# A change to a kernel

A Trainium2 kernel in Tile. Each change is traced through the code before it is run; then its result is given, and at the end why.

## The inputs

From the reference program:

~~~python
D_MODEL = 1024
BATCH = 1
SEQ = 512
DEPTH = 1
HEAD_DIM = 64
FOX_HEADS = 8
NSA_HEADS = 8
NSA_KV_GROUPS = 2
NSA_REP = NSA_HEADS // NSA_KV_GROUPS
CMP_BLOCK = 32
CMP_STRIDE = 16
CMP_HIDDEN = 256
SLC_BLOCK = 64
SLC_TOPK = 16
WINDOW = 512
Q_BLOCK = 128
REL_BUCKETS = 32
REL_MAX_DIST = 128
D_FF = 4 * D_MODEL
RMS_EPS = 1e-6
NEG_INF = -1e30
FORCED_SCORE = 1e4
SCALE = HEAD_DIM ** -0.5
FOX_W = FOX_HEADS * HEAD_DIM
NSA_W = NSA_HEADS * HEAD_DIM
KV_W = NSA_KV_GROUPS * HEAD_DIM
IN_SPLITS = (FOX_W, FOX_W, FOX_W, FOX_HEADS,
             NSA_W, KV_W, KV_W, KV_W, KV_W, KV_W, KV_W, 3 * NSA_HEADS,
             D_MODEL, D_MODEL)
IN_WIDTH = sum(IN_SPLITS)
N_META = 16
BLOCK = 128
PAD = BLOCK - N_META
WINDOW_2 = 128
A_HEADS = 8
A_KV_HEADS = 2
A_HEAD_DIM = 64
B_HEADS = 8
B_HEAD_DIM = 64
B_Q_RANK = 256
B_KV_RANK = 128
IDX_HEADS = 4
IDX_DIM = 64
TOPK_MAX = 256
N_BUCKETS = 32
MAX_DISTANCE = 128
TOTAL_HEADS = A_HEADS + B_HEADS
EPS = 1e-6
NEG = -1e30
def setup_inputs(seed=0):
    out = dict(first_inputs(seed))
    for name, value in second_inputs(seed + 1).items():
        if name != "x":
            out[name + "_2"] = value
    return out
def setup_inputs(seed=0):
    import zlib
    import numpy as np
    out = dict(_drawn_inputs(seed))
    spreads = {}
    factors = {'cmp_pe_k': 4.62,
     'b_gates_2': 8.0,
     'q_norm_g_2': 8.0,
     'kv_norm_g_2': 4.542,
     'idx_k_ln_g_2': 4.916,
     'idx_k_ln_b_2': 8.0,
     'sinks_2': 29.869,
     'rel_bias_2': 2.739,
     'ffn_norm_g_2': 3.489}
    for name, (base, spread) in spreads.items():
        noise = np.random.default_rng([zlib.crc32(name.encode()), seed]).standard_normal(out[name].shape)
        drawn = base * np.exp(spread * noise) if base else spread * noise
        out[name] = jnp.asarray(drawn.astype(out[name].dtype))
    for name, factor in factors.items():
        out[name] = (out[name] * factor).astype(out[name].dtype)
    return out
~~~

## The kernel

This version passes the check below. Parts that the changes do not touch are left out, as marked.

~~~python
from contextlib import ExitStack
import numpy as np
import concourse.bass as bass
import concourse.tile as tile
from concourse import mybir
F32 = mybir.dt.float32
F32R = mybir.dt.float32r
BF16 = mybir.dt.bfloat16
AF = mybir.ActivationFunctionType
OP = mybir.AluOpType
AX = mybir.AxisListType
PSUM = bass.MemoryType.PSUM
DRAM = bass.MemoryType.DRAM
P = 128
T = 512
D = 1024
KD = 8
# ... lines 18 to 23 stand in the diff
PTS = 384
PTW = 3 * PTS + T
F2_GROUPS = [8, 8, 6]
UKV, UQ = 6, 8
W_UB, W_ASC, W_UA = 656, 1008, 384
# ... lines 29 to 70 left out
ORDER = panel_order()
# ... lines 72 to 101 left out
    for n, src in (("brf", "w_br_fox"), ("brn", "w_br_nsa"), ("2bra", "w_branch_a_2"), ("2brb", "w_branch_b_2")):
# ... lines 103 to 147 left out
def vec_array(a):
    v = np.zeros((P, NPV), np.float32)
    def put(n, x):
# ... lines 151 to 171 left out
def shape_consts():
# ... lines 173 to 182 left out
    ident = np.eye(P, dtype=np.float32)
# ... lines 184 to 201 left out
class Core:
    def __init__(self, prog, nc):
        self.nc = nc
        self.vector, self.scalar = Engine(prog, nc.vector, "v"), Engine(prog, nc.scalar, "a")
# ... lines 206 to 212 stand in the diff
    tkp = 5, 5, 5, 0
    rsb = 0.3
    hop, rel, dl, dw = 0.23, 0.3, 1.0, 2.0
# ... lines 216 to 226 left out
        self.ev, self.open, self.end = [], {}, {}
        self.sq, self.promised = {}, set()
        self.rings, self.reads, self.left, self.seen = {}, {}, {}, set()
    def nm(self, s):
        self.cnt += 1
        return "%s_%d" % (s, self.cnt)
    def u(self, dt=F32, shape=(P, T), name="u"):
        return self.upool.tile(list(shape), dt, name=self.nm(name), tag="u", bufs=self.nu)
    def v(self, dt=F32, shape=(P, T), name="v"):
        return self.vpool.tile(list(shape), dt, name=self.nm(name), tag="v", bufs=self.nv)
    def kk(self, dt=F32):
        return self.kpool.tile([P, TK], dt, name=self.nm("kk"), tag="kk", bufs=self.nk)
    def tmp(self, dt=F32, shape=(P, T)):
# ... lines 240 to 248 left out
        return self.tpool.tile(list(shape), dt, name=self.nm("tmp"), tag="tmp", bufs=self.ntmp)
# ... lines 250 to 252 left out
    def small(self, shape, dt=F32, bufs=8):
        n = int(np.prod(shape[1:]))
        return self.cpool.tile(list(shape), dt, name=self.nm("sm"), tag="sm%d" % n, bufs=bufs)
    def ps(self, tag, steps=1):
# ... lines 257 to 261 left out
        t = self.pp.tile([P, T], F32, name=self.nm("ps" + tag), tag=tag, bufs=self.psb[tag])
# ... lines 263 to 271 left out
    def dma(self, dst, src, q=None):
# ... lines 273 to 277 left out
    def pv(self, n, k=0, w=1, rows=P):
        o = PV[n][0] + k
        return self.pvt[:rows, o:o + w]
# ... lines 281 to 283 left out
        ps = [x.tensor.name for x in aps if x.space == PSUM]
# ... lines 285 to 326 left out
        if label in self.promised:
# ... lines 328 to 331 left out
        self.ev.append(dict(t=self.time() + at, seq=self.cnt, label=label, steps=list(steps), after=after, prio=prio,
                            open=True, new=True))
# ... lines 334 to 491 left out
        def s1():
            for h, l, o in parts:
                nc.scalar.copy(h, raw[:, o:o + h.free_size()])
        def s2():
            for h, l, o in parts:
                self.lo(l, raw[:, o:o + h.free_size()], h)
# ... lines 498 to 502 left out
    def w_split_to(self, i):
        nc = self.nc
        while self.wsplit <= min(i, NPAN - 1):
            n = self.wsplit
            self.w_load_to(n)
            nm = ORDER[n]
# ... lines 509 to 513 left out
                hi = self.wpool.tile([P, 1024], F32R, name=self.nm("wh"), tag="wh", bufs=self.nwh)
                lo = self.wpool.tile([P, 1024], F32R, name=self.nm("wl"), tag="wl", bufs=self.nwh)
                def s1(hi=hi, raw=raw, w=w):
                    nc.scalar.copy(hi[:, 0:w], raw[:, 0:w])
                def s2(hi=hi, lo=lo, raw=raw, w=w, n=n):
                    e = nc.gpsimd if self.on_pool(n) else nc.vector
                    e.tensor_sub(lo[:, 0:w], raw[:, 0:w], hi[:, 0:w].bitcast(F32))
# ... lines 521 to 523 left out
    def w_get(self, name):
# ... lines 525 to 535 left out
    def hi(self, dst, src):
        self.nc.scalar.copy(dst, src)
    def lo(self, dst, src, hi):
        self.nc.vector.tensor_sub(dst, src, hi.bitcast(F32))
    def split(self, dst, src):
        self.hi(dst[0], src)
        self.lo(dst[1], src, dst[0])
    def mms(self, out, a, b, start, stop):
        self.nc.tensor.matmul(out, a, b, start=start, stop=stop, skip_group_check=True)
    def mm3(self, ps, ah, al, bh, bl, start, stop):
# ... lines 546 to 559 stand in the diff
                    self.ensure(x[2])
# ... lines 561 to 573 stand in the diff
        st = {}
        def s1():
            st["m"] = tmp()[0:rows, 0:w]
            nc.vector.tensor_scalar(st["m"], ps(), 1.0 / n, EPS, op0=OP.mult, op1=OP.add)
        def s2():
            nc.scalar.activation(out(), st["m"], AF.Ln)
            nc.scalar.activation(out(), out(), AF.Exp, scale=-0.5)
        def s3():
            m, y, a = st["m"], out(), tmp()[0:rows, 0:w]
            nc.vector.tensor_mul(a, y, y)
            nc.vector.scalar_tensor_tensor(a, a, -0.5, m, op0=OP.mult, op1=OP.mult)
            nc.vector.scalar_tensor_tensor(y, a, 1.5, y, op0=OP.add, op1=OP.mult)
# ... lines 586 to 588 left out
    def colsum(self, src, w=T):
        ps = self.ps("t")
        self.nc.tensor.matmul(ps[:, 0:w], self.ones, src, start=True, stop=True)
        return ps[:, 0:w]
    def norm(self, label, n, tiles, out, evac=None, w=T):
        self.promise(*tiles, again=True)
        st = self.sq[n] = {}
        r = {}
        def s0():
            r["ps"] = self.ps("t")[:, 0:w]
            self.nc.tensor.matmul(r["ps"], self.ones, st["sum"], start=True, stop=False)
        def s1():
            self.nc.tensor.matmul(r["ps"], self.ones, st["last"], start=False, stop=True)
        self.chain((label, "sum"), s0, after=tuple(tiles[:-1]) + (("sq", n),))
        steps = [lambda: evac(r["ps"])] if evac else self.rstd_steps(lambda: r["ps"], w, D, out=out)
        self.chain(label, s1, *steps, after=((label, "sum"), tiles[-1], ("sql", n)))
    def sq_chain(self, n, k, src, scale=None, pool=None):
        nc = self.nc
        st = self.sq[n]
# ... lines 608 to 627 left out
        def s1():
            nc.scalar.activation(dst[0], src, AF.Copy, scale=g)
        def s2():
            nc.vector.scalar_tensor_tensor(dst[1], src, g, dst[0][:].bitcast(F32), op0=OP.mult, op1=OP.subtract)
        return [s1, s2]
    def dump(self, name, src, k=None):
# ... lines 634 to 658 left out
    def scaled(self, ps, scale=None, R=None, rows=P):
        nc = self.nc
        t = self.tmp()
        R = self.R if R is None else R
# ... lines 663 to 667 left out
    def q_tile(self, label, scale, ps, put, fox=None):
        nc = self.nc
        st = {}
        def s1():
            st["t"] = self.scaled(ps, scale)
# ... lines 673 to 678 left out
        def s3():
            t = st["t"]
            res = []
            for hh in range(2):
# ... lines 683 to 686 left out
                if fox is not None:
                    qx = self.v(F32R, (68, T), name="qx")
                    self.dma(qx[0:64], qs[b:b + 64])
                    self.c_rows(label, qx, 2 * fox + hh, 2)
                res.append((qs, qx))
            put(res)
# ... lines 693 to 703 stand in the diff
                nc.tensor.transpose(pt[:, P * b:P * b + P], st["t"][:, P * b:P * b + P], self.ident)
            st["pt"] = pt[:].rearrange("p (b c) -> p b c", b=4)
        def s3():
            st["v"] = [self.v(F32R, (P, 4, P), name="vt") for _ in range(2)]
            for hh, vt in enumerate(st["v"]):
                self.hi(vt[:, :, 0:64], st["pt"][:, :, 64 * hh:64 * hh + 64])
        def s4():
# ... lines 711 to 717 stand in the diff
            self.q_tile("fq%d" % p, 0.125, ps, lambda r: self.fq.__setitem__(p, r), fox=p)
        def ev_k(j, ps):
            st = {}
            def s1():
                st["t"] = self.scaled(ps)
            def s2():
                st["k"] = [(self.v(F32R, name="ks"), self.v(F32R, (68, T), name="kl")) for _ in range(2)]
                for hh, (ks, kl) in enumerate(st["k"]):
# ... lines 726 to 739 left out
        ev, name = proj[n]
        return (name, self.dense(name, self.X, KD, ev, **k))
    def fl_evac(self, j, ps):
        nc = self.nc
        st = {}
        def s1():
            st["t"] = self.scaled(ps, rows=32)
            st["tri"] = self.v(name="tri")
            nc.scalar.dma_start(st["tri"], self.I["tri"])
# ... lines 749 to 770 left out
        def s4():
# ... lines 772 to 775 left out
        def s5():
# ... lines 777 to 789 left out
            def s1():
                st["t"] = self.scaled(ps)
# ... lines 792 to 801 left out
    def cmp_blk(self, c, kt2, out):
        nc = self.nc
        label = "blk" + c
# ... lines 805 to 815 left out
            def s2(st=st):
                st["h"] = self.v(F32R, name="blkh")
                self.hi(st["h"][:], st["f"][:])
            def s3(half=half, st=st):
                l = self.v(F32R, name="blkl")
                self.lo(l[:], st["f"][:], st["h"][:])
                out[half] = ((st["h"][:].rearrange("p (a m) -> p a m", a=8), l[:].rearrange("p (a m) -> p a m", a=8)))
            self.chain(label, s1, s2, s3, after=(c + "c",))
    def cmp_part(self, c, q, blk, acc):
        nc = self.nc
        self.ensure("blk" + c)
        wh, wl = self.w_get("w1%s%d" % (c, q))
        ps = self.ps("d")
# ... lines 829 to 841 left out
    def cmp_mlp(self, c, acc):
        nc = self.nc
        st = {}
        label = "mlp" + c
        wh, wl = self.w2[c]
# ... lines 847 to 852 left out
        def s2():
            nc.vector.tensor_mul(st["h"], st["e"], acc[c])
        def s3():
            pt = st["pt"] = self.ps("t")
            for k in range(2):
                nc.tensor.transpose(pt[:, 64 * k:64 * k + 64], st["h"][:, P * k:P * k + P], self.ident[0:64, 0:64])
# ... lines 859 to 889 left out
        self.chain(label, s1, s2, s3, f[0], f[1], f[2], after=((label, 3),))
# ... lines 891 to 894 left out
            def s1():
                st["t"] = self.scaled(ps)
            def s2():
                st["k"] = [(self.v(F32R, name="ks"), self.v(F32R, name="kl")) for _ in range(2)]
                for g, (ks, kl) in enumerate(st["k"]):
                    self.hi(ks[64 * g:64 * g + 64], st["t"][64 * g:64 * g + 64])
# ... lines 901 to 914 left out
    def gate(self, name, dst, m, mul=None, bias=None, pool=None):
# ... lines 916 to 923 left out
            def s2():
                nc.scalar.activation(st["t"], st["t"], AF.Exp, scale=-1.0, bias=0.0 if bias is None else bias)
            def s3():
                nc.scalar.activation(st["t"], st["t"], AF.Ln, bias=self.one)
# ... lines 928 to 939 left out
        return [self.apool.tile([P, PTW], F32R, name=self.nm("pt"), tag="pt%d" % x, bufs=1) for x in range(2)]
# ... lines 941 to 944 left out
                u["P"] = self.apool.tile([P, 1280], F32, name=self.nm("P"), tag="P", bufs=2)
# ... lines 946 to 953 left out
            def s3():
                nc.vector.reciprocal(l, l)
                if u.get("gate") is not None:
                    nc.vector.tensor_mul(l, l, u["gate"][:, i:i + 1])
# ... lines 958 to 965 left out
                u["pt"] = self.pt_tiles()
# ... lines 967 to 971 left out
                nc.tensor.transpose(pt[:, P * j:P * j + P], u["P"][:, o:o + P], self.ident)
# ... lines 973 to 979 left out
        hi, lo = u["pt"]
# ... lines 981 to 993 left out
    def o_done(self, h, store, label, do_split=True):
        p, hh = divmod(h, 2)
        def go(po):
            st = {}
            def s1():
                st["t"] = self.tmp()
                self.nc.scalar.copy(st["t"][0:64], po[64:128])
# ... lines 1001 to 1006 left out
            def s3():
                st["h"] = self.u(F32R, name="oh")
                self.hi(st["h"][:], self.opair[:])
# ... lines 1010 to 1013 left out
            steps = [s1, s2]
# ... lines 1015 to 1020 left out
        return tuple((label, h) for h in range(8))
# ... lines 1022 to 1024 left out
            def s1(p=p, st=st):
                st["h"] = self.u(F32R, name="oh")
                self.hi(st["h"][:], src[p][:])
            def s2(p=p, st=st):
                l = self.u(F32R, name="ol")
                self.lo(l[:], src[p][:], st["h"][:])
                dst[p] = (st["h"], l)
            self.chain(label, s1, s2)
    def cmp_bias(self):
        nc = self.nc
        self.cb = []
        for g in range(2):
# ... lines 1037 to 1040 left out
            def s0(g=g, bt=bt):
# ... lines 1042 to 1045 left out
            def s1(bt=bt, st=st):
                pb = st["p"] = self.ps("t")
                for i in range(4):
                    nc.tensor.transpose(pb[:, P * i:P * i + P], bt[:, P * i:P * i + P], self.ident)
            def s2(t=t, st=st):
                x = st["p"][:, 31:32]
                src = bass.AP(tensor=x.tensor, offset=x.offset, ap=[list(x.ap[0]), [32, 16], [-1, 32]])
                nc.scalar.copy(t[:].rearrange("p (a c) -> p a c", a=16), src)
            self.chain("cb", s0, s1, s2, after=("vad",))
    def bias_rows(self, label, oh, dst, rows, col, spans):
        nc = self.nc
        steps = []
# ... lines 1058 to 1064 left out
                    st["ps"] = ps = self.ps("s")
# ... lines 1066 to 1068 left out
                def s2(w=w, d=do + o - so, st=st):
                    nc.scalar.copy(dst[0:rows, d:d + w], st["ps"][0:rows, 0:w])
# ... lines 1071 to 1073 left out
    def cmp_unit(self, g):
# ... lines 1075 to 1077 left out
        st = {}
        label = ("pc", g)
        def s0():
            pss = st["ps"] = [self.ps("s"), self.ps("s")]
# ... lines 1082 to 1094 left out
                nc.vector.tensor_add(v[0], st["ps"][e][:, 0:256].rearrange("p (i a c) -> p i a c", i=4, a=2), v[1])
# ... lines 1096 to 1099 left out
        def s2():
            nc.scalar.activation(st["s"], st["s"], AF.Exp)
# ... lines 1102 to 1112 left out
        def s4():
            pt = st["pt"] = self.ps("t", 2)
            for i in range(4):
                nc.tensor.transpose(pt[:, P * i:P * i + P], st["s"][:, P * i:P * i + P], self.ident)
        def s5():
# ... lines 1118 to 1123 left out
        after = ("mlpk", "cb", "nq%d" % (2 * g), "nq%d" % (2 * g + 1))
        self.promise(*after)
        self.chain(label, s0, s1, s2, s3, s4, s5, s6, after=after)
    def block1_attention(self):
        nc, tc = self.nc, self.tc
        mm = nc.tensor.matmul
        with ExitStack() as c1:
            self.vpool = c1.enter_context(tc.tile_pool(name="v1", bufs=1))
            self.apool = c1.enter_context(tc.tile_pool(name="a1", bufs=1))
            self.nv = self.nv1
            self.pk = self.pk0
            self.x_load()
            tb = self.v(shape=(33, 24), name="tb")
            self.tb = [self.v(F32R, (33, 24), name="tb") for _ in range(2)]
            nc.vector.memset(tb[32:33], 1.0)
# ... lines 1139 to 1146 stand in the diff
                self.dma(t, self.I["oh"][:, T * k:T * k + T])
                oh.append(t)
            self.bias_rows("va", oh, va, 8, 0, ((0, W_UB, W_ASC),))
            self.bias_rows("v1", oh, v1, 8, 0, ((0, 0, 640),))
            self.bias_rows("v2", oh, v2, 16, 8, ((0, 0, W_UB), (W_UB, W_UB + W_ASC, W_UA)))
            self.kch = self.apool.tile([P, 64], F32R, name="kch")
            self.kcl = self.apool.tile([P, 64], F32R, name="kcl")
            self.vc = self.apool.tile([P, 2, 4, P], F32R, name="vc")
# ... lines 1155 to 1169 left out
            wh, wl = (self.v(F32R, name="w2") for _ in range(2))
# ... lines 1171 to 1207 left out
                    def s1():
                        ga[2 * m + j] = self.u(name="mga")
                        nc.scalar.copy(ga[2 * m + j], ps)
# ... lines 1211 to 1271 left out
            def s1():
                st["t"] = self.tmp()
                nc.vector.tensor_mul(st["t"], gb[k], ps)
                nc.vector.tensor_add(st["t"], st["t"], ga[k])
            def s2():
                st["h"] = self.u(F32R, name="mgh")
                self.hi(st["h"][:], st["t"][:])
            def s3():
                l = self.u(F32R, name="mgl")
                self.lo(l[:], st["t"][:], st["h"][:])
                self.merged[k] = (st["h"], l, ("mg", k))
            self.chain(("mg", k), s1, s2, s3, after=labels(k))
        yield from self.dense(name, x, 4, ev, sub=2)
# ... lines 1285 to 1298 left out
    def ffn1(self, x, after, last):
        nc = self.nc
        acc, hid = {}, {}
        def ev_a(n):
            def ev(j, ps):
                st = {}
                def s1():
                    st["r"] = self.tmp()
                    nc.scalar.activation(st["r"], ps, AF.Relu)
                def s2():
                    nc.vector.tensor_mul(st["r"], st["r"], st["r"])
                def s3():
                    st["h"] = self.v(F32R, name="hh")
                    self.hi(st["h"][:], st["r"][:])
                def s4():
# ... lines 1314 to 1318 left out
        def ev_b(m, g):
            def ev(j, ps):
                def s0():
                    acc[m] = self.v(name="acc")
                    nc.scalar.copy(acc[m], ps)
                def s1():
                    nc.vector.tensor_add(acc[m], acc[m], ps)
                def s2(src=None):
                    nc.vector.tensor_mul(acc[m], acc[m] if src is None else src, self.R2)
                    nc.vector.tensor_add(x[m], x[m], acc[m])
                steps, after_l = [[s0], [s1], [s1, s2], [lambda: s2(ps)] + (after(m) if g == 3 else [])][g], (("acc", m, g - 1),)
# ... lines 1330 to 1336 left out
        for g in range(4):
            self.stream([("a", self.dense("fa%d" % (8 * g + i), self.Xk, KD, ev_a(8 * g + i))) for i in range(8)])
            self.finish()
            if g == 0:
                self.chain("R2", lambda: nc.vector.tensor_mul(self.R2, self.R, self.R), after=("R",))
            if g == 3:
                last()
            self.stream([("b", self.dense("fb%d_%d" % (m, g), hx(g), 8, ev_b(m, g))) for m in range(8)])
            self.finish()
    def w_out(self, pre, x, after):
        nc = self.nc
        def ev(m):
            def go(j, ps):
                self.chain(("X", m), lambda: nc.vector.tensor_add(x[m], x[m], ps), *after(m))
# ... lines 1351 to 1358 stand in the diff
            for n, scale in sts:
                self.sq_chain(n, m, src, scale)
        return [a, b, sq]
    def x_load(self):
# ... lines 1363 to 1372 left out
        self.R = self.rkeep.tile([P, T], F32, name="Ra", tag="R", bufs=2)
        self.norm("R", 0, self.xl, lambda: self.R[:])
        for k in range(8):
            self.chain(("X", k), *self.x_steps(self.XD, k, x[k], self.pv("g_attn", k), [(0, None)], self.u),
                       at=3.0 + 1.0 * k)
    def dense_pair(self, names, evacs, Ms):
# ... lines 1379 to 1382 left out
        for j in range(KD + self.lag):
            for i, k in enumerate((j, j - self.lag)):
                if 0 <= k < KD:
                    self.ensure(("w", n + i))
                    x = self.Xk(k)
                    wh, wl = self.whl[n + i]
# ... lines 1389 to 1396 left out
    def block1(self):
        nc, tc = self.nc, self.tc
        self.XD, self.X, self.merged = {}, self.Xk, {}
        self.xl = tuple(("X", k) for k in range(8))
        self.block1_attention()
        with ExitStack() as c:
            self.vpool = c.enter_context(tc.tile_pool(name="vf1", bufs=1))
            self.pk = self.pk2
            self.nv = self.nvf
# ... lines 1406 to 1410 left out
            self.XD = {}
            self.R = self.rkeep.tile([P, T], F32, name="Rb", tag="R", bufs=2)
# ... lines 1413 to 1427 stand in the diff
                           after=("pb", "R1"))
            def s2():
                t = st["t"] = self.tmp()
                nc.vector.tensor_mul(t, N["R1"], N["R1"])
                nc.vector.tensor_mul(t, t, N["R"])
            def s3():
                nc.vector.tensor_mul(N["R"], N["R"], N["R1"])
            def resid(m):
                nc.vector.scalar_tensor_tensor(x[m], x[m], self.pv("g_final", m), N["R1"], op0=OP.mult, op1=OP.mult)
# ... lines 1437 to 1500 stand in the diff
                st["r"] = self.small([P, 5])
            def s4():
                nc.vector.tensor_tensor(st["k3"], st["k3"], st["r"][:].unsqueeze(2).to_broadcast([P, 5, 64]),
                                        op=OP.mult)
            def s5():
                k3 = st["k3"]
                p1, p2 = st["p"] = self.ps("t"), self.ps("t")
                for b in range(4):
                    nc.tensor.transpose(p1[0:64, P * b:P * b + P], k3[:, b], self.ident)
                nc.tensor.transpose(p2[0:64, 0:NMETA], k3[0:NMETA, 4], self.ident[0:NMETA, 0:NMETA])
            def s6():
                p1, p2 = st["p"]
                f = st["f"] = self.kk()
                g, b = self.pv("lng", rows=64), self.pv("lnb", rows=64)
                nc.vector.tensor_scalar(f[0:64, 0:NMETA], p2[0:64, 0:NMETA], g, b, op0=OP.mult, op1=OP.add)
                nc.vector.tensor_scalar(f[0:64, NMETA:TK], p1[0:64], g, b, op0=OP.mult, op1=OP.add)
            def s7():
                self.stack_k("ik", st["f"], 0, self.ik)
            self.chain("ik", s1, s2, s3,
# ... lines 1520 to 1526 stand in the diff
        st = {}
        def s1():
            st["k"] = ks, kl = self.kk(F32R), self.kk(F32R)
            self.hi(ks[b:b + 64], f[b:b + 64])
        def s2():
            ks, kl = st["k"]
            self.lo(kl[b:b + 64], f[b:b + 64], ks[b:b + 64])
            self.dma(ks[o:o + 64], ks[b:b + 64])
# ... lines 1535 to 1574 stand in the diff
            def s4():
                st["sq"], st["r"] = self.kk(), self.kk()
                nc.scalar.activation(st["sq"], st["f"], AF.Square)
            def s5():
                rs["a"] = self.colsum(st["sq"][:, 0:T], T)
                rs["b"] = self.colsum(st["sq"][:, T:TK], NMETA)
            def s6():
                nc.vector.scalar_tensor_tensor(st["f"], st["f"], self.pv("kvn"), st["r"], op0=OP.mult, op1=OP.mult)
            def s7():
                h = st["h"] = self.kk(F32R)
                self.hi(h[:], st["f"][:])
                f = st["f"]
                pt = st["pt"] = self.ps("t")
                for b in range(4):
                    nc.tensor.transpose(pt[:, P * b:P * b + P], f[:, NMETA + P * b:NMETA + P * b + P], self.ident)
                p2 = st["p2"] = self.ps("t")
                nc.tensor.transpose(p2[0:NMETA, 0:P], f[:, 0:NMETA], self.ident)
            def s8():
                l = self.kk(F32R)
                self.lo(l[:], st["f"][:], st["h"][:])
                self.ckT = (st["h"], l)
                h, l = self.mpool.tile([P, 4, P], F32R, name="ckh"), self.mpool.tile([P, 4, P], F32R, name="ckl")
# ... lines 1597 to 1607 stand in the diff
            st = {}
            dst = (self.v(F32R, name="bqh"), self.v(F32R, name="bql"))
            self.bq[k] = (dst[0], dst[1], ("bq", k))
            def s1():
                st["t"] = self.scaled(ps)
            def s2():
                nc.scalar.activation(dst[0], st["t"], AF.Copy, scale=self.pv("qn", k))
                s = st["s"] = self.v(name="bsq")
                nc.scalar.activation(s, st["t"], AF.Square)
            def s3():
                nc.vector.scalar_tensor_tensor(dst[1], st["t"], self.pv("qn", k), dst[0][:].bitcast(F32),
# ... lines 1619 to 1624 left out
            def s4():
# ... lines 1626 to 1635 left out
            def s1():
                st["t"] = self.scaled(ps, 0.125, self.Rq)
            def s2():
                st["h"] = self.u(F32R, name="qh")
                self.hi(st["h"][:], st["t"][:])
            def s3():
                l = self.u(F32R, name="ql")
                self.lo(l[:], st["t"][:], st["h"][:])
                self.qq[m] = (st["h"], l)
# ... lines 1645 to 1651 left out
        src = raw[:, T:2 * T].rearrange("p (h d) -> p h d", h=8)
# ... lines 1653 to 1675 left out
                def s1(ps=ps, n=n, st=st):
                    st["r"] = self.tmp()
                    nc.scalar.activation(st["r"][:, 0:n], ps[:, 0:n], AF.Relu)
# ... lines 1679 to 1700 left out
    def topk(self, i):
# ... lines 1702 to 1714 left out
        steps = [one] * 16 + [last] if i else [one] * 2 + [last_low]
        self.chain(("tk", i), *steps, after=(("sc", i), ("tk", i - 1)), prio=self.tkp[i])
    AOFF = [0, 144, 400, 656]
    def unA_S(self, c):
        def go(u):
# ... lines 1720 to 1724 left out
                u["P"] = self.apool.tile([P, 1344], F32, name=self.nm("P"), tag="P", bufs=2)
# ... lines 1726 to 1728 left out
            nm, l, Pt = u["m"], u["l"], u["P"]
# ... lines 1730 to 1742 left out
                def s1(d=d, w=w, p=p, i=i):
                    self.softmax_piece(d, self.back(wa[:, 0:w]), p, nm[:, i:i + 1], self.nsink[:, h:h + 1])
                def s2(p=p, i=i):
                    self.exp_piece(p, nm[:, i:i + 1], l[:, i:i + 1])
# ... lines 1747 to 1749 left out
                def s3():
                    nc.scalar.activation(es, nm, AF.Exp, bias=self.pv("sink", h))
# ... lines 1752 to 1766 left out
                u["pt"] = [t[:, 0:1024].rearrange("p (j q) -> p j q", j=4) for t in self.pt_tiles()]
# ... lines 1768 to 1785 left out
                def s1():
                    self.hi(h, src)
                    self.hi(mh[0:NMETA, 0:P], ms)
                def s2():
                    self.lo(l, src, h)
                    self.lo(ml[0:NMETA, 0:P], ms, mh[0:NMETA, 0:P])
# ... lines 1792 to 1798 left out
        hi, lo = u["pt"]
        mh, ml = self.amt
# ... lines 1801 to 1816 left out
        ps = self.ps("d", 2)
        self.mm3(ps, self.uk[0][b:b + 64, s], self.uk[1][b:b + 64, s], qh[b:b + 64], ql[b:b + 64], True, True)
        hi, lo = self.v(F32R, name="qah"), self.v(F32R, name="qal")
# ... lines 1820 to 1824 left out
    def unB_S(self, i):
        def go(u):
# ... lines 1827 to 1830 left out
                u["P"] = self.apool.tile([P, 1344], F32, name=self.nm("P"), tag="P", bufs=2)
                u["m"], u["l"] = self.small([P, 5]), self.small([P, 4])
            nm, l, Pt = u["m"], u["l"], u["P"]
# ... lines 1834 to 1849 left out
                def s1(c=c, d=d, bo=bo, m=m, mo=mo):
                    self.softmax_piece(d, self.back(u["w"][:, TK - bo - m:TK - bo]), Pt[:, mo:mo + m], nm[:, i + c:i + c + 1],
                                       3e38 if c == 0 else nm[:, i:i + 1])
# ... lines 1853 to 1855 left out
            def s2():
                self.exp_piece(p, nm[:, i + n - 1:i + n], l[:, i:i + 1])
            def s3():
                nc.vector.reciprocal(l[:, i:i + 1], l[:, i:i + 1])
# ... lines 1860 to 1866 left out
                u["pt"] = self.pt_tiles()
# ... lines 1868 to 1888 left out
        hi, lo = u["pt"]
# ... lines 1890 to 1902 left out
        ps = self.ps("d", 2)
# ... lines 1904 to 1910 left out
    def block2_attention(self):
        nc, tc = self.nc, self.tc
        with ExitStack() as c:
            self.vpool = c.enter_context(tc.tile_pool(name="v2", bufs=1))
            self.apool = c.enter_context(tc.tile_pool(name="a2", bufs=1))
            self.kpool = c.enter_context(tc.tile_pool(name="k2", bufs=1))
            self.mpool = c.enter_context(tc.tile_pool(name="m2", bufs=1))
# ... lines 1918 to 1920 left out
            self.nbg = self.mpool.tile([P, 16], F32, name="nbg")
            nc.vector.tensor_scalar_mul(self.nbg, self.pv("bga", 0, 16), -1.0)
            self.iw = self.mpool.tile([P, 4, 4], F32, name="iw")
            self.avm = self.mpool.tile([P, 2, P], F32R, name="avm")
            self.amt = (self.mpool.tile([P, T], F32R, name="amth"), self.mpool.tile([P, T], F32R, name="amtl"))
            self.cm = tuple(self.mpool.tile([P, P], F32R, name="cm" + x) for x in "hl")
            for x in (self.avm,) + self.amt + self.cm:
                nc.gpsimd.memset(x[:].bitcast(F32), 0.0)
            self.mk = self.mpool.tile([P, 1344], BF16, name="mk")
            self.sct = self.mpool.tile([P, 1344], F32, name="sct")
            self.identb = self.mpool.tile([P, P], BF16, name="identb")
# ... lines 1932 to 1938 stand in the diff
                def ev(j, ps):
                    k = 2 * m + j
                    self.chain(("bra", k), lambda: nc.vector.tensor_mul(ga[k], ga[k], ps), after=("2ga%d" % k,))
                yield from self.dense("2bra%d" % m, [oa[k] for k in range(4)], 4, ev, sub=2)
            def gate(c, m, dst):
                k = m + (8 if c == "b" else 0)
                n = "2g%s%d" % (c, m)
                return (n, self.gate(n, dst, m, bias=self.nbg[:, k:k + 1], pool=self.v if k > 13 else self.u))
# ... lines 1947 to 1984 left out
    def ffn2(self, x, after, last):
# ... lines 1986 to 1989 left out
                def s1():
                    gt[n] = self.v(name="gt")
                    nc.vector.tensor_mul(gt[n], ps, self.R)
                def s2():
                    nc.scalar.activation(gt[n], gt[n], AF.Silu)
# ... lines 1995 to 1999 left out
                def s1():
                    nc.vector.tensor_mul(gt[n], gt[n], ps)
                def s2():
                    st["h"] = self.v(F32R, name="hh")
                    self.hi(st["h"][:], gt[n][:])
# ... lines 2005 to 2010 left out
        def ev_d(m, g):
            def ev(j, ps):
                def s0():
                    acc[m] = self.v(name="acc")
                    nc.scalar.copy(acc[m], ps)
                def s1():
                    nc.vector.tensor_add(acc[m], acc[m], ps)
                def s2():
                    nc.vector.tensor_mul(acc[m], acc[m], self.R)
                    nc.vector.tensor_add(x[m], x[m], acc[m])
# ... lines 2021 to 2034 left out
            def s2():
                nc.vector.tensor_mul(acc[m][:, cs], ps, self.R[:, cs])
                nc.vector.tensor_add(x[m][:, cs], x[m][:, cs], acc[m][:, cs])
# ... lines 2038 to 2061 left out
    def block2(self):
        nc, tc = self.nc, self.tc
        self.block2_attention()
        with ExitStack() as c:
# ... lines 2066 to 2076 left out
            N, H = {}, T // 2
# ... lines 2078 to 2080 left out
                def s1():
                    nc.vector.tensor_mul(t[:, 0:H], x[m][:, cs], N["R"][:, cs])
                    nc.vector.tensor_mul(t[:, H:T], x[m + 1][:, cs], N["R"][:, cs])
                def s2():
                    nc.sync.dma_start(self.out[P * m:P * m + 2 * P, cs].rearrange("(j p) c -> p j c", j=2),
                                      t[:].rearrange("p (j c) -> p j c", j=2))
                self.chain("out", s1, s2, after=(("Rd", hb), ("xg", m, hb), ("xg", m + 1, hb)))
            def norms():
                R = N["R"] = self.rkeep.tile([P, T], F32, name="Rd", tag="R", bufs=2)
# ... lines 2090 to 2104 left out
    def build(self):
        nc, tc, ctx = self.nc, self.tc, self.ctx
        self.cpool = ctx.enter_context(tc.tile_pool(name="const", bufs=1))
        self.rkeep = ctx.enter_context(tc.tile_pool(name="rkeep", bufs=1))
# ... lines 2109 to 2112 left out
        self.pp = ctx.enter_context(tc.tile_pool(name="ps", bufs=1, space=PSUM))
# ... lines 2114 to 2117 left out
        self.cst, self.mw, self.ident = cst, cst[:, 0:T], cst[:, T:T + P]
        self.ones = self.cpool.tile([P, P], F32, name="ones")
# ... lines 2120 to 2166 left out
~~~

## The check

Each version is built for the chip and then run in the instruction-level simulator with its race detector on. The run must end, and the outputs must be finite and agree with the reference within bounds. A version can fail by a data race, a semaphore race, a deadlock, NaN or inf, wrong values, a read of memory that it has not written, or a refusal by the build. The simulator fills memory that was never written with NaN and refuses most reads of bytes that still belong to an earlier tile. Tile gives a tile its slot at its first write; tiles of one tag take their slots in the order in which the code first writes them, while other ready work may be reordered; a deadlock over slots is found when the kernel is built.

## Change 1, to the kernel above

~~~diff
--- before.py
+++ after.py
@@ -18,6 +18,7 @@
 DH = 64
 NMETA = 16
 TK = T + NMETA
+HT = TK // 2
 NEG = -1e30
 EPS = 1e-6
 NF2 = 22
@@ -206,7 +207,7 @@
         self.gpsimd, self.tensor = Engine(prog, nc.gpsimd, "p"), Engine(prog, nc.tensor, "t")
         self.sync = Engine(prog, nc.sync, "s")
 class Prog:
-    nu, nv1, nv2, nvf, nk = 34, 25, 10, 42, 7
+    nu, nv1, nv2, nvf, nk = 34, 25, 10, 41, 7
     nwr, nwh, ntmp, la = 3, 3, 4, 3
     psb = {"d": 3, "s": 2, "t": 2, "o": 1}
     early = 0.7
@@ -546,14 +547,13 @@
         self.mms(ps, ah, bh, start, False)
         self.mms(ps, ah, bl, False, False)
         self.mms(ps, al, bh, False, stop)
-    def dense(self, name, X, nk, evac, M=P, sub=1, meta=False, steps=1, tag="d"):
+    def dense(self, name, X, nk, evac, M=P, sub=1, steps=1, tag="d"):
         whl = None
         for j in range(sub):
             if whl is None:
                 whl = self.w_get(name)
             wh, wl = whl
             ps = self.ps(tag, steps)
-            pm = self.ps("s") if meta else None
             for k in range(nk):
                 x = X[k] if not callable(X) else X(k)
                 if len(x) > 2:
@@ -561,13 +561,29 @@
                 o = (j * nk + k) * M
                 a, b = wh[:, o:o + M], wl[:, o:o + M]
                 self.mm3(ps[0:M], a, b, x[0], x[1], k == 0, k == nk - 1)
-                if meta:
-                    self.mm3(pm[0:NMETA, 0:M], self.mh[:, k], self.ml[:, k], a, b, k == 0, k == nk - 1)
                 yield
-            if meta:
-                evac(j, ps, pm)
-            else:
-                evac(j, ps)
+            evac(j, ps)
+    def dense_meta(self, name, evac, M=P, tag="d"):
+        wh, wl = self.w_get(name)
+        ps = self.ps(tag), self.ps("s")
+        for k in range(KD):
+            self.X(k)
+            xh, xl = self.XM[k]
+            a, b = wh[:, k * M:k * M + M], wl[:, k * M:k * M + M]
+            for n, (w, x) in enumerate(((a, xh), (a, xl), (b, xh))):
+                for e in range(2):
+                    self.mms(ps[e][0:M, 0:HT], w, x[:, HT * e:HT * e + HT], k == 0 and n == 0, k == KD - 1 and n == 2)
+            yield
+        evac(ps)
+    def scaled_meta(self, dst, ps, rows=P, M=NMETA):
+        nc = self.nc
+        R, w = self.Rf, HT - M
+        nc.vector.tensor_mul(dst[0:rows, 0:w], ps[0][0:rows, M:HT], R[0:rows, M:HT])
+        nc.vector.tensor_mul(dst[0:rows, w:w + HT], ps[1][0:rows, 0:HT], R[0:rows, HT:TK])
+        if M:
+            m = self.small([P, M])
+            nc.vector.tensor_mul(m[0:rows], ps[0][0:rows, 0:M], R[0:rows, 0:M])
+            return m
     def rstd_steps(self, ps, w, n, rows=P, out=None, tmp=None):
         nc = self.nc
         tmp = tmp or self.tmp
@@ -693,11 +709,15 @@
         self.chain(label, s1, s2, s3, after=("R",))
     def c_rows(self, label, t, h, r):
         self.chain(label, lambda: self.dma(t[64:68], self.cscr[h, r:r + 4]), after=("fl",))
-    def v_tile(self, label, ps, put):
+    def v_tile(self, label, ps, put, meta=None):
         nc = self.nc
         st = {}
         def s1():
-            st["t"] = self.scaled(ps)
+            if meta is None:
+                st["t"] = self.scaled(ps)
+            else:
+                st["t"] = self.tmp()
+                st["m"] = self.scaled_meta(st["t"], ps)
         def s2():
             pt = self.ps("t", 2)
             for b in range(4):
@@ -711,7 +731,14 @@
             for hh, vt in enumerate(st["v"]):
                 self.lo(vt[:, :, 64:128], st["pt"][:, :, 64 * hh:64 * hh + 64], vt[:, :, 0:64])
             put(st["v"])
-        self.chain(label, s1, s2, s3, s4, after=("R",))
+        def m1():
+            st["pm"] = self.ps("t")
+            nc.tensor.transpose(st["pm"][0:NMETA, 0:P], st["m"], self.ident)
+        def m2():
+            src = st["pm"][0:NMETA, 0:P].rearrange("p (g d) -> p g d", g=2)
+            self.split((meta[0:NMETA, :, 0:64], meta[0:NMETA, :, 64:128]), src)
+        self.chain(label, s1, s2, s3, s4, *([] if meta is None else [m1, m2]),
+                   after=("R",) if meta is None else ("R", "meta"))
     def fox_proj(self, p):
         nc = self.nc
         def ev_q(j, ps):
@@ -1139,8 +1166,8 @@
             nc.sync.dma_start(tb[0:32], self.I["tbl"])
             self.chain("tb", lambda: self.hi(self.tb[0][:], tb[:]), lambda: self.lo(self.tb[1][:], tb[:], self.tb[0][:]),
                        at=18.0, prio=4)
-            v1 = self.apool.tile([8, 640], F32, name="v1")
             va, v2 = (self.apool.tile([P, PTW], F32, name="row", tag="pt%d" % x, bufs=1) for x in range(2))
+            v1 = va[0:8, W_ASC:W_ASC + 640]
             oh = []
             for k in range(4):
                 t = self.v(F32R, shape=(33, T), name="oh")
@@ -1351,8 +1378,16 @@
             return go
         self.stream([("wo", self.dense(pre + "%d" % m, self.merged_x, 8, ev(m))) for m in range(8)])
         self.finish()
-    def x_steps(self, X, m, src, g, sts, pool):
-        hi, lo = pool(F32R, name="xh"), pool(F32R, name="xl")
+    def x_steps(self, X, m, src, g, sts, pool, meta=False):
+        if meta:
+            hi, lo = self.XM[m] = pool(F32R, (P, TK), name="xh"), pool(F32R, (P, TK), name="xl")
+            def c(hi=hi, lo=lo):
+                self.hi(hi[:, 0:NMETA], self.mt[:, m])
+                self.nc.gpsimd.tensor_sub(lo[:, 0:NMETA], self.mt[:, m], hi[:, 0:NMETA].bitcast(F32))
+            self.chain(("xm", m), c, after=("mt",), prio=3)
+            hi, lo = hi[:, NMETA:TK], lo[:, NMETA:TK]
+        else:
+            hi, lo = pool(F32R, name="xh"), pool(F32R, name="xl")
         X[m] = (hi, lo)
         a, b = self.xg((hi, lo), src, g)
         def sq():
@@ -1413,15 +1448,17 @@
             self.R2 = self.v(name="R2")
             self.norm("R", 0, self.xl, lambda: self.R[:])
             self.w_out("wo", x, lambda m: self.x_steps(self.XD, m, x[m], self.pv("g_mlp", m), [(0, None)], self.v))
-            X2 = {}
-            gg = self.v(shape=(P, 8), name="gg")
+            X2, self.XM = {}, {}
+            gg = self.small([P, 8])
             nc.vector.tensor_mul(gg, self.pv("g_final", 0, 8), self.pv("g2", 0, 8))
             x2 = tuple(("x", k) for k in range(8))
             N = {}
             st = {}
             def norms():
                 N["R1"] = self.rkeep.tile([P, T], F32, name="R1", tag="R", bufs=2)
-                N["R"] = self.rkeep.tile([P, T], F32, name="Rt", tag="R", bufs=2)
+                self.Rf = self.rkeep.tile([P, TK], F32, name="Rt", tag="R", bufs=2)
+                N["R"] = self.Rf[:, NMETA:TK]
+                self.meta_prep(self.Rf)
                 self.norm("R1", 0, x2, lambda: N["R1"][:])
                 self.norm("pb", 1, x2, None, evac=lambda ps: nc.scalar.copy(N["R"], ps))
                 self.chain("Rt", s2, *self.rstd_steps(lambda: st["t"][:], T, D, out=lambda: N["R"][:]), s3,
@@ -1437,64 +1474,57 @@
                 nc.sync.dma_start(self.xscr[m], x[m])
                 self.dump("x1", x[m][:], m)
             self.ffn1(x, lambda m: self.x_steps(X2, m, x[m], gg[:, m:m + 1],
-                                                [(0, None), (1, self.pv("g_final", m))], self.u), norms)
+                                                [(0, None), (1, self.pv("g_final", m))], self.u, True), norms)
             self.ensure(*x2)
             self.R = N["R"]
             self.chain("R", lambda: None, after=("Rt",))
             for m in range(8):
                 self.chain("resid", lambda m=m: resid(m), after=("R1",), prio=7)
-            self.X = lambda k: (self.ensure(("x", k)), X2[k])[1]
-    def meta_prep(self):
-        nc = self.nc
-        mt = self.v(shape=(P, 8, NMETA))
+            self.X = lambda k: (self.ensure(("x", k), ("xm", k)), X2[k])[1]
+    def meta_prep(self, R):
+        nc = self.nc
+        mt, self.mt = self.v(shape=(P, 8, NMETA), name="mt"), self.v(shape=(P, 8, NMETA), name="mt")
         nc.sync.dma_start(mt, self.I["metaT"])
-        self.mh = self.mpool.tile([P, 8, NMETA], F32R, name="mh")
-        self.ml = self.mpool.tile([P, 8, NMETA], F32R, name="ml")
-        t = self.v(shape=(P, 8, NMETA))
-        self.rm = self.mpool.tile([P, 1], F32, name="rm")
         st = {}
         def s0():
-            nc.vector.tensor_tensor(t, mt, self.pv("g2", 0, 8).unsqueeze(2).to_broadcast([P, 8, NMETA]), op=OP.mult)
-        def s0a():
-            self.hi(self.mh[:], t[:])
+            nc.vector.tensor_tensor(self.mt, mt, self.pv("g2", 0, 8).unsqueeze(2).to_broadcast([P, 8, NMETA]),
+                                    op=OP.mult)
             nc.scalar.activation(mt, mt, AF.Square)
-        def s0b():
-            self.lo(self.ml[:], t[:], self.mh[:])
         def s1():
             st["ps"] = ps = self.ps("t")
             for k in range(8):
-                nc.tensor.matmul(ps[0:NMETA, 0:2], mt[:, k], self.ones[:, 0:2], start=(k == 0), stop=(k == 7))
-        self.chain("meta", s0, s0a, s0b, s1,
-                   *self.rstd_steps(lambda: st["ps"][0:NMETA, 0:1], 1, D, rows=NMETA,
-                                    out=lambda: self.rm[0:NMETA], tmp=lambda: self.small([P, 1])), at=8.0)
-    def mT(self):
-        return self.mpool.tile([P, P], F32, name=self.nm("mT"), tag="mT", bufs=2)
+                nc.tensor.matmul(ps[:, 0:NMETA], self.ones, mt[:, k], start=(k == 0), stop=(k == 7))
+        self.chain("mt", s0, at=4.0)
+        self.chain("meta", s1, *self.rstd_steps(lambda: st["ps"][:, 0:NMETA], NMETA, D, out=lambda: R[:, 0:NMETA],
+                                                tmp=lambda: self.small([P, NMETA])), after=("mt",))
     def idx_k(self):
-        def ev(j, ps, pm):
+        def ev(ps):
             nc = self.nc
             st = {}
             def s1():
-                st["t"] = self.scaled(ps, rows=68)
+                st["t"] = self.tmp()
+                st["m"] = self.scaled_meta(st["t"], ps, rows=68)
                 k = st["k"] = self.tmp()
                 k3 = st["k3"] = k[:, 0:320].rearrange("p (b c) -> p b c", b=5)
                 nc.gpsimd.memset(k3[:, 4], 0.0)
-                nc.vector.tensor_scalar_mul(k3[0:NMETA, 4], pm[0:NMETA, 0:64], self.rm[0:NMETA])
             def s2():
                 pt = self.ps("t")
                 for b in range(4):
                     nc.tensor.transpose(pt[:, 68 * b:68 * b + 68], st["t"][0:68, P * b:P * b + P],
                                         self.ident[0:68, 0:68])
+                nc.tensor.transpose(pt[0:NMETA, 272:336], st["m"][0:64], self.ident[0:64, 0:64])
+                st["zm"] = pt[0:NMETA, 272:336]
                 st["z"] = pt[:, 0:272].rearrange("p (b c) -> p b c", b=4)
             def s3():
                 k3, z = st["k3"], st["z"]
                 nc.vector.tensor_copy(k3[:, 0:4], z[:, :, 0:64])
+                nc.vector.tensor_copy(k3[0:NMETA, 4], st["zm"])
                 nc.vector.tensor_scalar_mul(self.iw, z[:, :, 64:68], 0.0625)
                 s = self.small([P, 5])
                 nc.vector.tensor_reduce(s, k3, axis=AX.X, op=OP.add)
                 nc.vector.tensor_scalar_mul(s, s, 1.0 / 64)
                 nc.vector.tensor_tensor(k3, k3, s[:].unsqueeze(2).to_broadcast([P, 5, 64]), op=OP.subtract)
-                q = self.tmp()
-                q3 = q[:, 0:320].rearrange("p (b c) -> p b c", b=5)
+                q3 = st["t"][:, 0:320].rearrange("p (b c) -> p b c", b=5)
                 nc.vector.tensor_mul(q3, k3, k3)
                 v = st["v"] = self.small([P, 5])
                 nc.vector.tensor_reduce(v, q3, axis=AX.X, op=OP.add)
@@ -1520,7 +1550,7 @@
                        *self.rstd_steps(lambda: st["v"][:], 5, 64, out=lambda: st["r"][:],
                                         tmp=lambda: self.small([P, 5])), s4, s5, s6, s7,
                        after=("R", "meta"))
-        yield from self.dense("2ik", self.X, KD, ev, M=68, meta=True, tag="o")
+        yield from self.dense_meta("2ik", ev, M=68, tag="o")
     def stack_k(self, label, f, b, dst):
         nc = self.nc
         o = 64 - b
@@ -1535,40 +1565,23 @@
             self.dma(kl[o:o + 64], kl[b:b + 64])
             dst[b // 64] = (ks, kl)
         self.chain(label, s1, s2)
-    def meta_cols(self, st, ps, pm):
-        nc = self.nc
+    def meta_cols(self, st, ps):
         def s1():
-            f = st["f"] = self.kk()
-            nc.vector.tensor_mul(f[:, NMETA:TK], ps, self.R)
-            t = st["mt"] = self.mT()
-            nc.vector.tensor_scalar_mul(t[0:NMETA], pm[0:NMETA, 0:P], self.rm[0:NMETA])
-        def s2():
-            pt = st["pt"] = self.ps("t")
-            nc.tensor.transpose(pt[:, 0:NMETA], st["mt"][0:NMETA], self.ident[0:NMETA, 0:NMETA])
-        def s3():
-            nc.vector.tensor_copy(st["f"][:, 0:NMETA], st["pt"][:, 0:NMETA])
-        return [s1, s2, s3]
+            st["f"] = self.kk()
+            self.scaled_meta(st["f"], ps, M=0)
+        return [s1]
     def a_k(self):
-        def ev(j, ps, pm):
+        def ev(ps):
             st = {}
             def s4():
                 for g in range(2):
                     self.stack_k("ak", st["f"], 64 * g, self.ak)
-            self.chain("ak", *self.meta_cols(st, ps, pm), s4, after=("R", "meta"))
-        yield from self.dense("2ak", self.X, KD, ev, meta=True)
+            self.chain("ak", *self.meta_cols(st, ps), s4, after=("R", "meta"))
+        yield from self.dense_meta("2ak", ev)
     def a_v(self):
-        def ev(j, ps, pm):
-            nc = self.nc
-            self.v_tile("av", ps, self.av.extend)
-            def s1():
-                t = self.mT()
-                nc.vector.tensor_scalar_mul(t[0:NMETA], pm[0:NMETA, 0:P], self.rm[0:NMETA])
-                src = t[0:NMETA].rearrange("p (g d) -> p g d", g=2)
-                self.split((self.avm[0:NMETA, :, 0:64], self.avm[0:NMETA, :, 64:128]), src)
-            self.chain("av", s1, after=("meta",))
-        yield from self.dense("2av", self.X, KD, ev, meta=True)
+        yield from self.dense_meta("2av", lambda ps: self.v_tile("av", ps, self.av.extend, meta=self.avm))
     def b_kv(self):
-        def ev(j, ps, pm):
+        def ev(ps):
             nc = self.nc
             st = {}
             rs = {}
@@ -1597,11 +1610,11 @@
                 self.split((h[:], l[:]), st["pt"][:].rearrange("p (b c) -> p b c", b=4))
                 self.ck = (h, l)
                 self.split((self.cm[0][0:NMETA], self.cm[1][0:NMETA]), st["p2"][0:NMETA, 0:P])
-            self.chain("bkv", *self.meta_cols(st, ps, pm), s4, s5,
+            self.chain("bkv", *self.meta_cols(st, ps), s4, s5,
                        *self.rstd_steps(lambda: rs["a"], T, P, out=lambda: st["r"][:, 0:T]),
                        *self.rstd_steps(lambda: rs["b"], NMETA, P, out=lambda: st["r"][:, T:TK]),
                        s6, s7, s8, after=("R", "meta"))
-        yield from self.dense("2bkv", self.X, KD, ev, meta=True)
+        yield from self.dense_meta("2bkv", ev)
     def b_q(self, k):
         def ev(j, ps):
             nc = self.nc
@@ -1932,7 +1945,6 @@
             nc.vector.tensor_copy(self.identb, self.ident)
             self.nsink = self.mpool.tile([P, 8], F32, name="nsink")
             nc.vector.tensor_scalar_mul(self.nsink, self.pv("sink", 0, 8), -1.0)
-            self.meta_prep()
             oa, oaf, ob, ga, gb = {}, {}, {}, {}, {}
             def bra(m):
                 self.ensure("oa")
~~~

### Trace

1. Hunks in order.
 - `HT = 264`; `nvf` 42 to 41 (tag "v" of pool vf1).
 - `dense` loses `meta`. New `dense_meta` uses one bank of `tag` and one of "s", 264 columns each. New `scaled_meta` uses tag sm16.
 - `v_tile` gains m1 and m2 (PSUM "t", `avm`).
 - `v1` becomes columns 1008:1648 of `va` (tag pt0).
 - `x_steps` gains `meta`: u tiles [P, 528], `XM`, label ("xm", m), a GpSimd subtract.
 - `gg` moves from "v" to sm8. `Rt` grows to `Rf` [P, 528] in tag "R". `meta_prep` moves into `norms`, using vf1 "v" tiles.
 - `idx_k`, `meta_cols`, `a_k`, `a_v`, `b_kv` take a pair of banks. `mh`, `ml`, `rm` and `mT` go from mpool, and block 2 no longer calls `meta_prep()`.

2. Index arithmetic of `dense_meta`. e=0 reads columns 0:264 and e=1 reads 264:528. 528 = TK, so the tile is covered exactly. Each bank receives 8*3 = 24 matmuls. `start` is true only at k=0, n=0, and `stop` only at k=7, n=2. The products are hi·hi, hi(w)·lo(x) and lo(w)·hi(x), the same three as in `mm3`. Could the two interleaved groups clear each other's written bits? The Trainium skill's PSUM page says a `first_mm` clears only the 2 KiB bank of its output. `self.ps(tag)` and `self.ps("s")` are separate [P, 512] tiles, hence separate banks, so each start clears only its own. 264 columns stay within the 512 limit.

3. `scaled_meta` with M=16: w=248. `dst[0:248] = ps0[16:264]*R[16:264]`, and `dst[248:512] = ps1[0:264]*R[264:528]`. Token 0 is column 16, so token 247 comes from column 263 and token 248 from column 264. There is no gap. With M=0: w=264, and `dst` is a `kk` tile of 528 columns, written 0:264 and 264:528. Each instruction has one PSUM input and one SBUF input, which VectorE accepts. Both start at partition 0.

4. Who writes `Rf`? Columns 0:16 come from the "meta" chain (`out=lambda: R[:, 0:NMETA]`). Columns 16:528 come from the "pb" copy, then the "Rt" steps through `N["R"] = self.Rf[:, NMETA:TK]`. The consumers `ik`, `ak`, `bkv` and `av` all carry `after=("R", "meta")`, and "R" comes after "Rt". Both parts are written first.

5. Does writing `Rf` before `R1` trouble tag "R" with 2 slots? The earlier holders are Ra and Rb. Ra served block 1 attention. The last printed read of Rb is `tensor_mul(self.R2, self.R, self.R)` at g == 0, while `norms` runs at g == 3. Both slots can come free without either new tile, so the changed order makes no cycle. The later `Rd` needs results that come after every read of `Rf`.

6. `meta_prep` values. `self.mt = mt * g2`, then `mt` is squared in place; Tile orders the ScalarE write after the VectorE read. `matmul(ps[:, 0:16], self.ones, mt[:, k])` sums over partitions and over k=0..7, and every row receives the sum for each meta token. With n = D, `rstd_steps` gives [P, 16], which matches a multiplication along columns. Previously the same statistic sat in [16, 1] for the transposed layout. The values agree.

7. The meta columns of X. `c` writes hi[:, 0:16] by a ScalarE copy to F32R and lo[:, 0:16] by GpSimd; all operands are in SBUF, so GpSimd may do it. The defaults `hi=hi, lo=lo` bind the full tiles before `hi, lo` are narrowed to 16:528. `dense_meta` calls `self.X(k)`, which ensures ("x", k) and ("xm", k). `self.mt` exists because `last()` runs before the g=3 "b" stream. Nothing is read unwritten.

8. Slots of vf1 "v". In `ffn1` the long-lived tiles are 16 of XD, 1 of R2, 16 of hidden hi/lo and 8 of acc, 41 in all; `gg` made 42. Without `gg`, 41 serve the same load. Two `mt` tiles are added: could they block? `norms` runs after the g=3 "a" stream and `finish()`, where the matmuls reading XD have been written, so up to 16 slots come free independently of `mt`. That closes the deadlock question.

9. Lifetime of `mt`. `self.mt` lives in vf1, and the xm chains have prio 3. `ensure(*x2)` names only ("x", k); could an xm chain be issued after vf1 closes? "mt" starts at about 4.0 after `norms`, and 8 passes of 8 k-steps follow. xm(7) is registered in the last evacuation and depends only on "mt", while x(7) still waits for acc, scaling and split. It is therefore ready earlier than the chain being ensured. The scheduler's body is left out, so this remains a residual risk and not a finding.

10. `v1` inside `va`. `va` takes span `(0, W_UB, W_ASC)`, columns 0:1008; `v1` spans 1008:1648; PTW = 1152+512 = 1664. The two are disjoint and in bounds. `bias_rows` slices `dst[0:rows, d:d + w]`, which works on a view. The pt0 slot now waits for the readers of `v1` too. The row chains are opened in the order va, v1, v2, and pt1 already waits for v2, the later one. The lines that read v1 are left out.

11. `v_tile` with meta. m is [128, 16], all rows written since rows=P. The transpose gives [16, 128] in `pm`, and m2 splits it as (g, d) into `avm[0:16, :, 0:64]` and `[..., 64:128]`. The zeroed remainder of `avm` is ordered by Tile. `ps("t", 2)` serves s3 and s4 before m1 takes its own bank.

12. `idx_k`. m[0:68] is written and m[0:64] transposed to pt[0:16, 272:336]; the four others fill 0:272 and 336 < 512, so there is no overlap. `k3[0:16, 4]` is copied after the memset of `k3[:, 4]`. `q3` reuses `st["t"]`, whose last read is the PE transposes; Tile orders that write, and one tmp slot is saved. With `rows=68`, columns 64:68 for `iw` still come through z.

13. `b_kv`: `meta_cols` yields a full `f`, then Square, colsum 0:512 and 512:528, as before. `a_k` uses the same `f`. Two fewer PSUM "t" steps are needed.

14. Space. Tag u grows 34*64 = 2176 bytes and tag R 128. sm16 adds at most 512 and sm8 at most 256, if new: at most 3072. Block 1 attention frees 2560, vf1 frees 2048, and block 2 frees 512+512+1024+32 = 2080. Growth is at most about 1 KiB in a phase. The total cannot be formed from the printed lines.

15. `gg` in sm8 needs to live only until the ("x", m) chains. No printed line in that phase takes another sm8 tile, so no rotation blocks on it.

16. Weighing. No certain fault was found. The riskiest new access is the `dense_meta` read of columns 0:16 of `XM[k]`, closed by `self.ensure(("x", k), ("xm", k))`. The remaining risks are the unseen space slack and the vf1 lifetime of `self.mt`. The forecast is that the version passes.

Verdict before the run: it passes the check (chance of passing: 75 in 100).

### Result

The version passed the check. It also gave the right result on a Trainium2 chip.

## Why change 1 passed

A near version read memory that it had not written, or went out of bounds:

~~~text
RuntimeError: Attempt to read data for sbuf tensor xh_1793_6687 (id: 919) accessed memory that's potentially conflicting with
  - ol_942_3145 (line 235, 
~~~

From that version to this one:

~~~diff
--- before.py
+++ after.py
@@ -1382,5 +1382,5 @@
         if meta:
             hi, lo = self.XM[m] = pool(F32R, (P, TK), name="xh"), pool(F32R, (P, TK), name="xl")
-            def c():
+            def c(hi=hi, lo=lo):
                 self.hi(hi[:, 0:NMETA], self.mt[:, m])
                 self.nc.gpsimd.tensor_sub(lo[:, 0:NMETA], self.mt[:, m], hi[:, 0:NMETA].bitcast(F32))
~~~

The easiest place to break is the binding of `hi` and `lo` in `x_steps`. `c` is deferred through `self.chain(("xm", m), c, after=("mt",), prio=3)`. Right after that, `hi, lo = hi[:, NMETA:TK], lo[:, NMETA:TK]` rebinds both names to the token view.

`def c(hi=hi, lo=lo):` captures the full [P, 528] tiles first, so `hi[:, 0:NMETA]` means columns 0:16, the ones `dense_meta` reads as `x[:, HT * e:HT * e + HT]` with e=0.

The near version had `def c():`. Python looks the names up when the deferred step runs, by then the views. Slice 0:16 of a view that starts at 16 is columns 16:32. Nothing wrote columns 0:16, and the meta values aimed at token columns instead.

The message fits: a read of `xh_1793_6687` met bytes still belonging to `ol_942_3145`, an older tile that is likely a previous holder of a u slot. The reading instruction is not named; `dense_meta` with e=0 is the likely one.

The rule comes from Python's closure semantics in the code and from the check's refusal of bytes owned by an earlier tile. `self.ensure(("x", k), ("xm", k))` does not help by itself: it makes sure that `c` was issued, not where `c` writes.

The trace in hindsight. The forecast was right. Step 7 decided it: "The defaults `hi=hi, lo=lo` bind the full tiles before `hi, lo` are narrowed to 16:528" is exactly what the near version lacked. Recounted: 8*3 = 24 matmuls per bank, 16+1+16+8 = 41 slots, and 2176+128+512+256 = 3072 bytes all hold.

The last step credits the ensure call as the closing line. It gives the order, while the default arguments give the address.

The result settles the doubts left by steps 9, 10 and 14: the life of `self.mt` in vf1, the unseen readers of `v1`, and the space total. Steps 9 and 10 rested on left-out lines. The chip run also gave the right result, so the pass is not a simulator matter alone.

To carry over. When a change defers a nested function and then rebinds a name it uses to a slice of the same tile, check which object the function sees when it runs, and recount the columns it writes against those the consumer reads.
